# A change to a kernel

A Trainium2 kernel in raw Bass. Each change is traced through the code before it is run; then its result is given, and at the end why.

## The inputs

From the reference program:

~~~python
D_MODEL = 1024
BATCH = 1
SEQ = 1024
DEPTH = 1
DEC_BATCH = 8
DEC_SEQ = 1
PAST_LEN = 8192
PAGE_SIZE = 128
D_MIX = 2 * D_MODEL
D_SSD = D_MIX // 2
SSD_HEAD_DIM = 64
SSD_HEADS = D_SSD // SSD_HEAD_DIM
SSD_STATE = 128
SSD_GROUPS = 2
CONV_K = 4
SSD_CONV_DIM = D_SSD + 2 * SSD_GROUPS * SSD_STATE
D_MLSTM = D_MIX - D_SSD
MLSTM_HEADS = 4
MLSTM_DK = D_MLSTM // MLSTM_HEADS
MLSTM_DV = D_MLSTM // MLSTM_HEADS
CHUNK = 128
PEER_HEADS = 8
PEER_NKEYS = 128
PEER_EXPERTS = PEER_NKEYS * PEER_NKEYS
PEER_DKEY = 256
PEER_TOPK = 16
PEER_BLOCK = 256
ALPHA = (2.0 * DEPTH) ** 0.25
BETA = (8.0 * DEPTH) ** -0.25
LN_EPS = 1e-5
IN_SPLITS = (D_SSD, SSD_CONV_DIM, SSD_HEADS, D_MLSTM, D_MLSTM, D_MLSTM, MLSTM_HEADS, MLSTM_HEADS)
IN_COLS = sum(IN_SPLITS)
kernel_name = 'hybrid_ssd_mlstm_peer_step'
~~~

The reference program's inputs, by name, type and shape:

~~~text
x_prompt: float32 [1, 1024, 1024]
x_sample: float32 [8, 1, 1024]
state_ssd: float32 [1, 8, 16, 64, 128]
state_ssd_conv: float32 [1, 8, 3, 1536]
state_mlstm_c: float32 [1, 8, 4, 256, 256]
state_mlstm_n: float32 [1, 8, 4, 256]
state_mlstm_m: float32 [1, 8, 4]
state_mlstm_conv: float32 [1, 8, 3, 1024]
w_in: float32 [1, 1024, 5656]
conv_ssd_w: float32 [1, 4, 1536]
conv_ssd_b: float32 [1, 1536]
dt_bias: float32 [1, 16]
a_log: float32 [1, 16]
d_skip: float32 [1, 16]
ssd_norm_g: float32 [1, 1024]
conv_m_w: float32 [1, 4, 1024]
conv_m_b: float32 [1, 1024]
w_mq: float32 [1, 4, 256, 256]
w_mk: float32 [1, 4, 256, 256]
b_igate: float32 [1, 4]
b_fgate: float32 [1, 4]
mlstm_norm_g: float32 [1, 4, 256]
w_out: float32 [1, 2048, 1024]
ln1_g: float32 [1, 1024]
ln1_b: float32 [1, 1024]
peer_wq: float32 [1, 1024, 2048]
peer_keys: float32 [1, 8, 2, 128, 128]
peer_u: float32 [1, 16384, 1024]
peer_v: float32 [1, 16384, 1024]
ln2_g: float32 [1, 1024]
ln2_b: float32 [1, 1024]
~~~

## The kernel

This version passes the check below. Parts that the changes do not touch are left out, as marked.

~~~python
import concourse.bass as bass
from concourse import mybir
from concourse.alu_op_type import AluOpType as ALU
from contextlib import ExitStack
import numpy as np
P = 128
D = 1024
KD = D // P
SEQ = 1024
CH = 128
NCH = SEQ // CH
NSMP = 8
NTOK = SEQ + NSMP
NPAD = SEQ + CH
NH, HD, NST, NG = 16, 64, 128, 2
MH, DK = 4, 256
KT = DK // P
NCT = 20
BT0, CT0, UT0 = 8, 10, 12
PH, NK, TOPK = 8, 128, 16
NE = NK * NK
NHC = 2 * PH
# ... lines 23 to 26 left out
ALPHA = 2.0 ** 0.25
EPS = 1e-5
BIG = 1e30
# ... lines 30 to 35 stand in the diff
    def link(self, ins):
        ins.then_inc(self.sem, 1)
        self.n += 1
        self.eng.wait_ge(self.sem, self.base + self.n)
    def link_plain(self, ins):
        self.link(ins)
        self.eng.sem_inc(self.plain, 1)
def steps(eng, n, first=0):
    if first == 0:
        yield 0
    with eng.Fori(max(first, 1), n) as i:
# ... lines 47 to 53 left out
def free(eng, sem, value):
    if not isinstance(value, int) or value > 0:
        eng.wait_ge(sem, value)
def build(nc, a, o):
    f32, f32r = mybir.dt.float32, mybir.dt.float32r
    ACT = mybir.ActivationFunctionType
    def dram(name, shape, dt=f32):
        return nc.dram_tensor(name, shape, dt).ap()
    cht_d = dram("cht_d", (NCH, P, NCT, CH))
    chs_d = dram("chs_d", (P, NCT, NSMP))
    tok_d = dram("tok_d", (6, NTOK, 512))
    rows_d = dram("rows_d", (NCH, NROW, CH))
    rows_s_d = dram("rows_s_d", (NROW, NSMP))
    wp_d = dram("wp_d", (NHC, P, KD, NK))
    mixt_d = dram("mixt_d", (NPAD // CH, P, 16, CH))
    bc_d = dram("bc_d", (NSMP, 4, P))
    ych_d, pr_d = dram("ych_d", (P, 8, NSMP)), dram("pr_d", (P, 8, NSMP))
    num_d = dram("num_d", (NSMP, D))
    top = ExitStack()
    with top:
# ... lines 74 to 81 left out
        PB = top.enter_context(nc.psum_tensor("PB", [P, 8, 512], f32))
        ident = top.enter_context(nc.sbuf_tensor("ident", [P, P], f32))
        def two(b):
            return PB[:, b:b + 2, :].rearrange("p a n -> p (a n)")
        s_pre = nc.alloc_semaphore(name="scan_preloaded")
        with ExitStack() as ctx:
            def sb(name, shape, dt=f32):
                return ctx.enter_context(nc.sbuf_tensor(name, shape, dt))
            with ExitStack() as early:
                def sbe(name, shape):
                    return early.enter_context(nc.sbuf_tensor(name, shape, f32))
# ... lines 93 to 96 left out
                pre = wmq_e, wmk_e, rb_e, cht_e
# ... lines 98 to 101 left out
            with ExitStack() as tok:
                def sbt(name, shape, dt=f32):
                    return tok.enter_context(nc.sbuf_tensor(name, shape, dt))
# ... lines 105 to 196 left out
            with nc.Block() as block:
# ... lines 198 to 432 left out
                def _(act):
# ... lines 434 to 492 left out
                    for i, func in enumerate((ACT.Silu, ACT.Copy, ACT.Sigmoid)):
                        for u in range(18):
# ... lines 495 to 528 left out
                            if (i, u) in SCALED:
# ... lines 530 to 532 left out
                                for h in range(MH):
                                    last = nc.scalar.activation(hcs[n % 2][:, 2 * h:2 * h + 2, :], hcs[n % 2][:, 2 * h:2 * h + 2, :], ACT.Copy,
                                                                scale=hml[:, MH + h, n:n + 1])
# ... lines 536 to 548 left out
                def _(pool):
# ... lines 550 to 554 left out
                    def split(parts, src, half, done, n):
                        pool.sem_inc(s_go, 1)
                        nc.gpsimd.tensor_copy(parts[0][:, :, :], src).then_inc(half, 1)
                        pool.wait_ge(half, n)
                        nc.gpsimd.tensor_tensor(parts[1][:, :, :], src, parts[0][:, :, :].bitcast(f32), ALU.subtract).then_inc(done, 1)
# ... lines 560 to 579 left out
                def _(dve):
# ... lines 581 to 665 left out
                    def sample_rows():
                        dve.wait_ge(hs["cols"], 16 * 11)
                        nc.vector.tensor_tensor(hws[:, :, :], hml[:, 2 * MH:3 * MH, :], hml[:, 0:MH, :], ALU.subtract).then_inc(ms["arg"], 1)
# ... lines 669 to 701 left out
                    dve.wait_ge(hs["red"], NSMP)
                    nc.vector.tensor_tensor(hyc[:, :, :], hyc[:, :, :], hred[:, :, :], ALU.add).then_inc(hs["sum"], 1)
        end_phase()
# ... lines 705 to 719 stand in the diff
    B = NSMP
    def sb(name, shape, dt=f32):
        return ctx.enter_context(nc.sbuf_tensor(name, shape, dt))
    def sb2(name, shape):
        return [sb(f"{name}{q}", shape) for q in range(2)]
    wmq, wmk, rb, cht = pre
    sb("wmq_hold", [P, MH, KT, DK]), sb("wmk_hold", [P, MH, KT, DK])
    sb("rb_hold", [P, R_DT, CH])
    xtok, xdt, xdec, dx = (sb(n, [P, D]) for n in ("xtok", "xdt", "xdec", "dx"))
    btok = sb("btok", [P, NG * NST])
# ... lines 730 to 735 stand in the diff
    def wide(ap, n):
        return ap.unsqueeze(2).to_broadcast([ap.shape[0], ap.shape[1], n])
    gs, gm, dsk = sb("gs", [P, D]), sb("gm", [P, D]), sb("dsk", [P, NH])
# ... lines 739 to 742 left out
    cols = sb2("cols", [P, NROW])
    e_ea, e_wi, e_em = sb2("e_ea", [P, NH]), sb2("e_wi", [P, MH]), sb2("e_em", [P, MH])
    e_hd, e_wo = sb2("e_hd", [P, NH]), sb2("e_wo", [P, MH])
# ... lines 746 to 764 stand in the diff
    DVE_LINKS = 9
    def gate_y(ch, r, z, y):
        ch.link(V.tensor_tensor(y, y, z, ALU.mult))
        V.tensor_tensor_reduce(out=sq[0:r, :], in0=y, in1=y, scale=1.0 / D, scalar=EPS,
                               op0=ALU.mult, op1=ALU.add, accum_out=rs[0:r, 0:1])
# ... lines 770 to 774 left out
    def head_out(dve, ch, r, em, n, y, num, qn, den, og, meanwhile=None):
# ... lines 776 to 784 left out
        V.tensor_scalar(rs[0:r, 1:5], rs[0:r, 1:5], EPS, None, ALU.add).then_inc(s["dve_var"], 1)
# ... lines 786 to 796 left out
        V.tensor_tensor(heads(mix[0:r, D:2 * D], DK), num[:, :, 0:DK], heads(og, DK), ALU.mult).then_inc(s["dve_mix"], 1)
    def root(act, r, n):
        act.wait_ge(s["dve_var"], n + 1)
        S.activation(rs[0:r, :], rs[0:r, :], ACT.Ln).then_inc(s["act_ln"], 1)
        act.wait_ge(s["act_ln"], n + 1)
        S.activation(rs[0:r, :], rs[0:r, :], ACT.Exp, scale=-0.5).then_inc(s["act_rs"], 1)
# ... lines 803 to 807 left out
    def mix_store(act, r, n):
        act.wait_ge(s["pe_tr"], n + 1)
        free(act, s["stored"], 16 * n)
        if r < CH:
            act.wait_ge(s["pad"], 1)
        for j in range(4):
            last = S.copy(mixT[:, 4 * j:4 * j + 4, 0:r], PB[:, 4 + j, :].rearrange("p (a n) -> p a n", n=CH)[:, :, 0:r])
        last.then_inc(s["act_mt"], 1)
        act.wait_ge(s["act_mt"], n + 1)
        act.dma_start(mixt_d[n], mixT[:, :, :]).then_inc(s["stored"], 16)
    with nc.Block() as block:
        @block.sync
        def _(sp):
            for i, q in pairs():
                free(sp, s["pe_a"], i)
                sp.dma_start(rows[:, :], rows_d[i]).then_inc(s["rows"], 16)
# ... lines 824 to 826 left out
                if i == 0:
                    sp.wait_ge(s_pre, 64)
                    sp.sem_inc(s["rb"], 16)
                    sp.sem_inc(s["ch"], 16)
                    sp.sem_inc(s["wqk"], 32)
                else:
                    sp.dma_start(rb[:, :, :].rearrange("p r t -> p (r t)"), rows_d[i, 0:R_DT, :].rearrange("r t -> (r t)").partition_broadcast(P)).then_inc(s["rb"], 16)
                    free(sp, s["pe_ys"], i)
                    sp.dma_start(cht[:, :, :], cht_d[i]).then_inc(s["ch"], 16)
                if i == 0:
                    sp.dma_start(gs[:, :], a["ssd_g"].partition_broadcast(P)).then_inc(s["w"], 16)
                    sp.dma_start(gm[:, :], a["mlstm_g"].partition_broadcast(P)).then_inc(s["w"], 16)
                    sp.dma_start(dsk[:, :], a["d_skip"].partition_broadcast(P)).then_inc(s["w"], 16)
# ... lines 840 to 845 stand in the diff
                    sp.dma_start(e_ems[:, :], rows_s_d[R_MT:R_MT + MH, :].rearrange("h b -> b h"),
                                  allow_slow_non_contiguous=True).then_inc(ss["ld"], 16)
                    for dst, j in ((z_s, 0), (o_s, 4)):
                        sp.dma_start(dst[:, :].rearrange("p (j n) -> p j n", j=2),
                                     tok_d[j:j + 2, SEQ:NTOK, :].rearrange("j t n -> t j n")).then_inc(ss["ld"], 16)
                    sp.dma_start(num_s[:, :], num_d).then_inc(ss["ld"], 16)
                free(sp, s["dve_mix"], i)
                sp.sem_inc(s["passed"], 1)
                for j in (0, 4):
                    sp.dma_start(zo[:, j // 2:j // 2 + 2, :], tok_d[j:j + 2, bass.ds(i * CH, CH), :].rearrange("j t n -> t j n")).then_inc(s["zo"], 16)
            def late_w_out(n):
                sp.dma_start(wo[:, 4 * n:4 * n + 4, :], a["w_out"][:, 4 * n:4 * n + 4, :]).then_inc(s_wo[n], 16)
# ... lines 858 to 869 left out
            late_w_out(2)
            sp.wait_ge(s["pe_nx"], NCH)
# ... lines 872 to 878 stand in the diff
        def _(pe):
            def sample_start():
                pe.wait_ge(ss["ld"], 16 * 6)
                for h in range(MH):
                    for k in range(KT):
                        T.matmul(PB[0:B, 6, h:h + 1], pr[:, h * KT + k, :], onec[:, :], start=k == 0, stop=k == KT - 1)
                for j in range(8):
                    last = T.transpose(two(4)[0:B, j * P:(j + 1) * P], ych[:, j, :], ident[:, :])
                last.then_inc(ss["turned"], 1)
                pe.wait_ge(ss["kept"], 1)
            for i, q in pairs():
                free(pe, s["dve_c1"], i)
                pe.wait_ge(s["rows"], 16 * (i + 1))
                pe.sem_inc(s["passed"], 1)
# ... lines 893 to 914 left out
                pe.sem_inc(s["passed"], 1)
# ... lines 916 to 951 left out
                for h in range(MH):
                    last = T.matmul(PB[:, 4 + h, 0:DK + 1], L[:, NH + h, :], v1[:, h, :], start=True, stop=True)
                last.then_inc(s["pe_ni"], 1)
                pe.wait_ge(s["act_nx"], i + 1)
                for j in range(4):
                    last = T.matmul(PB[:, j, 0:DK + 1], kw[:, j * P:(j + 1) * P], v1[:, j // KT, :], start=True, stop=True)
                last.then_inc(s["pe_c1"], 1)
                pe.wait_ge(s["dve_num"], i + 1)
# ... lines 960 to 981 stand in the diff
            def sample_start():
                act.wait_ge(ss["ld"], 16 * 6)
                S.activation(e_ems[:, :], e_ems[:, :], ACT.Exp, scale=-1.0)
                act.wait_ge(ss["turned"], 1)
                S.copy(den_s[:, 0:4], PB[0:B, 6, 0:4])
                S.copy(y_s[:, :], two(4)[0:B, :]).then_inc(ss["kept"], 1)
            act.wait_ge(s["setup"], 1)
            for i, q in pairs():
# ... lines 990 to 995 left out
                S.copy(xtok[:, :], two(0)).then_inc(s["act_xt"], 1)
# ... lines 997 to 1005 left out
                S.activation(e_ws[q][:, :], e_ws[q][:, :], ACT.Exp).then_inc(s["act_small"], 1)
# ... lines 1007 to 1009 left out
                for h in range(NH):
                    if h == 2:
                        act.wait_ge(s["pe_bk"], i + 1)
                        free(act, s["pe_st"], i)
                        S.activation(kT[:, :, :].rearrange("p a n -> p (a n)"), two(6), ACT.Copy, scale=DK ** -0.5).then_inc(s["act_k"], 1)
                    if h == 10:
                        act.wait_ge(s["pe_b"], i + 1)
                        free(act, s["pe_nx"], i)
                        S.copy(qT[:, :, :].rearrange("p a n -> p (a n)"), two(4)).then_inc(s["act_qk"], 1)
# ... lines 1019 to 1029 left out
                for h in range(MH):
                    last = S.activation(nx[:, h, :], PB[:, h, 0:DK + 1], ACT.Copy, scale=e_wi[q][:, h:h + 1])
                last.then_inc(s["act_nx"], 1)
            root(act, P, NCH - 1)
            act.wait_ge(s["dve_c2"], NCH)
            S.copy(nst[:, :].unsqueeze(2), cst[:, :, DK:DK + 1]).then_inc(ss["nst"], 1)
            act.dma_start(o["p_ssd"], hT[:, :]).then_inc(s["outs"], 16)
            act.dma_start(o["p_c"], cst[:, :, 0:DK]).then_inc(s["outs"], 16)
            act.wait_ge(ss["nst"], 1)
            act.dma_start(o["p_n"], nst[:, :]).then_inc(s["outs"], 16)
# ... lines 1040 to 1045 stand in the diff
        def _(pool):
            G.memset(maskp[:, :], 0.0).then_inc(s["mask"], 1)
            pool.wait_ge(s["mask"], 1)
# ... lines 1049 to 1051 left out
            for i, q in pairs():
                masked_rows(pool, i)
                pool.wait_ge(s["act_xt"], i + 1)
                G.tensor_tensor(e_de[q][:, :], cols[q][:, R_NACS:R_NACS + NH], rb[:, R_NACS:R_NACS + NH, CH - 1], ALU.subtract)
                G.tensor_tensor(e_ws[q][:, :], cols[q][:, R_G:R_G + MH], rb[:, R_M:R_M + MH, CH - 1], ALU.subtract).then_inc(s["pool_arg"], 1)
# ... lines 1057 to 1061 left out
                G.tensor_tensor(heads(dx[:, :], HD), heads(xtok[:, :], HD), wide(dsk[:, :], HD), ALU.mult).then_inc(s["pool_dx"], 1)
                pool.wait_ge(s["act_small"], i + 1)
                free(pool, s["pe_hn"], i)
                G.tensor_tensor(heads(xdec[:, :], HD), heads(xdt[:, :], HD), wide(e_de[q][:, :], HD), ALU.mult).then_inc(s["pool_xdec"], 1)
# ... lines 1066 to 1069 left out
                G.tensor_tensor(heads(hT[:, :], HD), heads(hT[:, :], HD), wide(e_hd[q][:, :], HD), ALU.mult).then_inc(s["pool_hs"], 1)
            pool.wait_ge(ss["ld"], 16 * 6)
            G.tensor_tensor(o_s[:, :], o_s[:, :], gm[0:B, :], ALU.mult).then_inc(s["pool_og"], 1)
        @block.vector
        def _(dve):
# ... lines 1075 to 1079 left out
            cp = Chain(dve, c_p, 0, s["passed"])
            z = zo[:, 0:2, :].rearrange("p a n -> p (a n)")
            for i, q in pairs():
# ... lines 1083 to 1086 left out
                V.tensor_tensor(heads(xdt[:, :], HD), heads(xtok[:, :], HD), wide(cols[q][:, R_DT:R_DT + NH], HD), ALU.mult).then_inc(s["dve_xdt"], 1)
                dve.wait_ge(s["act_small"], i + 1)
                dve.wait_ge(s["pe_kk"], i + 1)
                V.tensor_tensor(heads(kw[:, :], DK), heads(two(0), DK), wide(e_ws[q][:, :], DK), ALU.mult).then_inc(s["dve_kw"], 1)
# ... lines 1091 to 1100 left out
                V.tensor_tensor(ysb[:, :], two(0), dx[:, :], ALU.add).then_inc(s["dve_y"], 1)
                dve.wait_ge(s["pe_ys"], i + 1)
                V.tensor_tensor(heads(yst[:, :], HD), heads(two(4), HD), wide(e_ea[q][:, :], HD), ALU.mult).then_inc(s["dve_ys"], 1)
                dve.wait_ge(s["pool_hs"], i + 1)
                dve.wait_ge(s["pe_hn"], i + 1)
                V.tensor_tensor(hT[:, :], hT[:, :], two(6), ALU.add).then_inc(s["dve_h"], 1)
# ... lines 1107 to 1120 left out
                head_out(dve, ch, P, e_em[q][:, :], i, ysb[:, :], num[:, :, :], num[:, :, DK], den[:, :], og[:, :])
                assert ch.n == DVE_LINKS, ch.n
            dve.wait_ge(s["dve_mix"], NCH)
            dve.wait_ge(ss["ld"], 16 * 6)
            dve.wait_ge(ss["kept"], 1)
            gate_y(cp, B, z_s[:, :], y_s[:, :])
# ... lines 1127 to 1132 stand in the diff
    X = mybir.AxisListType.X
    PB, ident, two, sem, wo, s_wo = (L_[k] for k in ("PB", "ident", "two", "sem", "wo", "s_wo"))
    mixt_d, wp_d = (L_[k] for k in ("mixt_d", "wp_d"))
    V, S, T = nc.vector, nc.scalar, nc.tensor
    GATHERED, DENSE, SAMPLE = 5, (5, 6, 7), 8
    ORDER = (0, 1, 5, 6, 2, 7, 3, 4, 8)
    PICK = {t: p for p, t in enumerate(ORDER)}
    NP = len(ORDER)
# ... lines 1141 to 1150 left out
    def dram(name, shape, dt=f32):
# ... lines 1152 to 1185 left out
    with ExitStack() as ctx:
        def sb(name, shape, dt=f32):
            return ctx.enter_context(nc.sbuf_tensor(name, shape, dt))
        with ExitStack() as first:
            first.enter_context(nc.sbuf_tensor("wo_hold", [P, 16, D], f32))
            wp = first.enter_context(nc.sbuf_tensor("wp", [P, NHC, KD, NK], f32))
        with ExitStack() as second:
            def sb2(name, shape):
                return second.enter_context(nc.sbuf_tensor(name, shape, f32))
# ... lines 1195 to 1204 left out
            xraw = sb2("xraw", [P, KD, TD])
# ... lines 1206 to 1208 left out
        uts = sb("uts", [P, 2, 2, KD, P], f32r)
# ... lines 1210 to 1212 left out
        xds = sb("xds", [P, 2, KD, TD], f32r)
        vbd += [sb(f"vbd{n}", [P, D])[:, :] for n in (4, 5, 6, 7)]
        wd, hg = sb("wd", [P, 2, TD]), sb("hg", [P, 2, TD])
        wgs = sb("wgs", [P, NSMP, NSMP])
        sb("spare", [P, 4 * TD - NSMP * NSMP])
        work = sb("work", [P, 2 * D])
        mt = sb("mt", [P, 2, 4, CH])
        x1 = sb("x1", [P, D])
        x1T = sb("x1T", [P, KD, CH])
        gb1, gb2 = sb("gb1", [P, D]), sb("gb2", [P, D])
        vals = sb("vals", [P, NHC, TOPK])
        idx = sb("idx", [P, NHC, TOPK], u32)
        idf = idx[:, :, :].bitcast(f32)
        pos = sb("pos", [P, PH, TOPK], u32)
# ... lines 1227 to 1233 stand in the diff
        res = sb("res", [P, 4, PH, TOPK])
        topv = res[:, 0, :, :]
        res_ix = res[:, 3, :, :].rearrange("p h k -> p (h k)").bitcast(u32)
        exf = sb("exf", [P, PH, TOPK])
# ... lines 1238 to 1243 stand in the diff
        dg, fold = sb("dg", [P, 2, 2, 64]), sb("fold", [P, 64])
        x1g_a, acc_a = sb("x1g", [P, D]), sb("acc", [P, D])
        st7, mv7 = sb("st7", [P, 2, 6]), sb("mv7", [P, 2])
# ... lines 1247 to 1249 left out
        acc_b = x1T[:, :, :].rearrange("p k t -> p (k t)")
        x1s = (work[:, 0:D], work[:, D:2 * D], mt[:, :, :, :].rearrange("p a j t -> p (a j t)"), x1g_a[:, :], acc_b)
# ... lines 1252 to 1277 left out
        def tok(t):
            return slice(t * CH, (t + 1) * CH)
        with nc.Block() as block:
# ... lines 1281 to 1288 stand in the diff
                    if p == 1:
                        sp.wait_ge(s["x1c"], 1)
                    free(sp, s["x1t"], p)
                    free(sp, s["x1st"], 16 * (p - 1))
                    sp.dma_start(x1[:, :], a["x_tok"][tok(ORDER[p]), :]).then_inc(s["xr"], 16)
                def wide(dst, name, done):
                    sp.dma_start(dst, a[name].partition_broadcast(P)).then_inc(done, 16)
# ... lines 1296 to 1332 left out
                def load_v(b):
                    if b < 3:
                        sp.wait_ge(s["sco"], 4 * NP)
# ... lines 1336 to 1347 left out
                        sp.wait_ge(s["ws"], 8 * (j - 1))
                    sp.dma_start(gbd[:, j % 2, :, :], gd_d[:, :, j * 256:(j + 1) * 256].rearrange("g p w -> p g w")).then_inc(s_gb[j % 2], 16)
                def load_xs(n):
# ... lines 1351 to 1365 stand in the diff
                for t in range(SD):
                    q, at = background(t)
                    p = q + 1
                    if at == 0 and q + 2 < NP:
                        load_mt(q + 2, 1)
                    if at == 6 and q + 2 < NP:
                        load_mt(q + 2, 2)
                    if at == 10 and q + 2 < NP:
                        load_mt(q + 2, 3)
                    if at == 15 and p + 1 < NP:
                        load_x(p + 1)
# ... lines 1377 to 1388 left out
                    if t == 242:
                        sp.wait_ge(s["mixg"], 4 * NP - 3)
# ... lines 1391 to 1394 left out
                    if t == 254:
                        sp.wait_ge(s["x1"], NP)
                        wide(gb1[:, :], "ln2_g", s["gl1"])
                        wide(gb2[:, :], "ln2_b", s["gl2"])
                    if t == 274:
                        sp.wait_ge(s["sco"], 4 * NP)
# ... lines 1401 to 1413 left out
                    if t == 304:
                        sp.wait_ge(s["stored"], 16)
# ... lines 1416 to 1421 left out
                for b in range(NBLK):
# ... lines 1423 to 1435 left out
                    if block_slot(b) <= 420 < block_slot(b + 1):
                        sp.wait_ge(s["pick"], NP - 1)
                        sp.wait_ge(s["mixg"], 4 * NP - 3)
# ... lines 1439 to 1441 left out
                    if block_slot(b) <= 560 < block_slot(b + 1):
# ... lines 1443 to 1445 left out
                        sp.wait_ge(s["stored"], 16 * 4)
# ... lines 1447 to 1473 left out
                    pool.sem_inc(s["passed"], 1)
# ... lines 1475 to 1486 left out
                    pool.sem_inc(s["passed"], 1)
# ... lines 1488 to 1505 left out
                    pool.sem_inc(s["passed"], 1)
                    gather((vbf if b < NB else ub)[:, b % NB, :], "peer_v", ixs[:, b:b + 1], s_vs[b])
            @block.vector
            def _(dve):
                ch = Chain(dve, c_p, 0, s["passed"])
                def norm1(p, step):
                    if step == 0:
                        dve.wait_ge(s["mixg"], 4 * p + 1)
                        dve.wait_ge(s["xr"], 16 * (p + 1))
                        V.scalar_tensor_tensor(x1[:, :], x1[:, :], ALPHA, two(2), ALU.mult, ALU.add).then_inc(s["stt"], 1)
                        dve.wait_ge(s["stt"], p + 1)
                    elif step == 1:
                        V.bn_stats(st6[:, 0, :], x1[:, 0:512])
                        ch.link_plain(V.bn_stats(st6[:, 1, :], x1[:, 512:D]))
                    elif step == 2:
                        ch.link(V.bn_aggr(mv[:, :], st6[:, :, :]))
                        V.tensor_scalar(mv[:, 1:2], mv[:, 1:2], EPS, None, ALU.add).then_inc(s["var"], 1)
                    elif step == 3:
                        dve.wait_ge(s["sq"], p + 1)
                        ch.link(V.reciprocal(mv[:, 1:2], mv[:, 1:2]))
                    elif step == 4:
                        dve.wait_ge(s["gl1"], 16)
                        V.scalar_tensor_tensor(x1[:, :], x1[:, :], mv[:, 0:1], gb1[:, :], ALU.subtract, ALU.mult).then_inc(s["mulg"], 1)
                        dve.wait_ge(s["mulg"], p + 1)
                    else:
                        dve.wait_ge(s["gl2"], 16)
                        V.scalar_tensor_tensor(x1[:, :], x1[:, :], mv[:, 1:2], gb2[:, :], ALU.mult, ALU.add).then_inc(s["x1"], 1)
# ... lines 1533 to 1538 left out
                    dve.sem_inc(s["passed"], 1)
# ... lines 1540 to 1557 left out
                def pick(p, part, step):
# ... lines 1559 to 1608 left out
                    else:
                        V.scalar_tensor_tensor(exf[:, hs, :], res[:, 0, hs, :], float(NK), res[:, 1, hs, :], ALU.mult, ALU.add).then_inc(s["hf"], 1)
# ... lines 1611 to 1623 left out
                def norm2(r, step):
# ... lines 1625 to 1629 left out
                    elif step == 2:
                        ch.link(V.bn_aggr(mv7[:, :], st7[:, :, :]))
                        V.tensor_scalar(mv7[:, 1:2], mv7[:, 1:2], EPS, None, ALU.add).then_inc(s["yvar"], 1)
# ... lines 1633 to 1635 left out
                    elif step == 7:
                        dve.wait_ge(s["gl1"], 32)
                        V.scalar_tensor_tensor(y, y, mv7[:, 0:1], gb1[:, :], ALU.subtract, ALU.mult).then_inc(s["ymul"], 1)
                        dve.wait_ge(s["ymul"], r + 1)
                    elif step == 12:
                        dve.wait_ge(s["gl2"], 32)
                        V.scalar_tensor_tensor(y, y, mv7[:, 1:2], gb2[:, :], ALU.mult, ALU.add).then_inc(s["y"], 1)
                def add_sums(r):
                    dve.wait_ge(s["pv"], min((r + 1) * CH, PE_ROWS) // 2)
                    if r < 2:
                        V.scalar_tensor_tensor(acc[r], x1g[r], ALPHA, two(0), ALU.mult, ALU.add).then_inc(s["ysum"], 1)
                    else:
                        V.tensor_tensor(acc[r], acc[r], two(0), ALU.add).then_inc(s["ysum"], 1)
# ... lines 1649 to 1666 left out
                def u_low(b, x):
                    dve.wait_ge(s["utc"], 2 * b + x + 1)
                    V.tensor_tensor(uts[:, b % 2, 1, 4 * x:4 * x + 4, :].rearrange("p k e -> p (k e)"), PB[:, 7, :],
                                    uts[:, b % 2, 0, 4 * x:4 * x + 4, :].rearrange("p k e -> p (k e)").bitcast(f32), ALU.subtract).then_inc(s["utl"], 1)
                dve.wait_ge(s["iou"], 1)
                V.tensor_copy(iof[:, :], iou).then_inc(s["iota"], 1)
                dve.wait_ge(s["iota"], 1)
                V.memset(ones4[:, :], TOPK - 1)
                V.tensor_tensor(fold[:, :], ident[:, 0:64], ident[:, 64:128], ALU.add)
# ... lines 1676 to 1684 stand in the diff
                    pick(0, 0, step)
                for t in range(SLOTS):
                    c, h, k = t // CH, t % CH // TOPK, t % TOPK
# ... lines 1688 to 1720 left out
                    if t in ACC0:
                        n = ACC0[t]
                        if n == 3:
                            dve.wait_ge(s["sco"], 4 * NP)
                            dve.wait_ge(s["xtst"], 16 * ND)
                        if n in (2, 4):
                            dve.wait_ge(s["stored"], 16 * {2: 2, 4: 3}[n])
                        dve.wait_ge(s_xg[(n - 1) % 2], 16 * ((n + 1) // 2))
                        V.tensor_scalar(acc[n], x1g[n], ALPHA, None, ALU.mult).then_inc(s["acc0"], 1)
# ... lines 1730 to 1733 left out
                    for v in v_rows(t):
                        if v >= PE_ROWS:
# ... lines 1736 to 1739 left out
                            V.scalar_tensor_tensor(y, vbf[:, v % NB, :], wg[:, hv % 2, col:col + 1], y, ALU.mult, ALU.add).then_inc(s["ax"], 1)
# ... lines 1741 to 1756 left out
                    if t == 316:
# ... lines 1758 to 1760 left out
                        dve.wait_ge(s["sco"], 4 * NP)
# ... lines 1762 to 1778 left out
                for d in range(ND):
# ... lines 1780 to 1784 left out
                    V.tensor_scalar(mvd[:, d, 1:2], mvd[:, d, 1:2], EPS, None, ALU.add).then_inc(s["yvar"], 1)
                for d in range(ND):
# ... lines 1787 to 1789 left out
                    V.scalar_tensor_tensor(x1d[:, d, :], x1d[:, d, :], mvd[:, d, 1:2], gb2[:, :], ALU.mult, ALU.add).then_inc(s["y"], 1)
# ... lines 1791 to 1797 left out
                V.tensor_scalar(mv[0:r, 1:2], mv[0:r, 1:2], EPS, None, ALU.add).then_inc(s["yvar"], 1)
# ... lines 1799 to 1801 left out
                V.scalar_tensor_tensor(x1[0:r, :], x1[0:r, :], mv[0:r, 1:2], gb2[0:r, :], ALU.mult, ALU.add).then_inc(s["y"], 1)
            @block.scalar
            def _(act):
                def evac_scores(p, n):
                    act.wait_ge(s["sco"], 4 * p + n + 1)
                    if p:
                        act.wait_ge(s["hf"], parts_before(p - 1) + (n // 2 if p > 1 else n) + 1)
                    S.copy(work[:, n * 512:(n + 1) * 512], PB[:, 4 + n, :]).then_inc(s["scc"], 1)
                def root1(p):
                    act.wait_ge(s["var"], p + 1)
                    S.activation(mv[:, 1:2], mv[:, 1:2], ACT.Sqrt).then_inc(s["sq"], 1)
# ... lines 1813 to 1815 left out
                def evac_x1(p):
                    act.wait_ge(s["x1t"], p + 1)
                    free(act, s["sco"], 4 * p)
                    if p:
                        free(act, s["xtst"], 16 * sum(ORDER[n] in DENSE for n in range(p)))
                    S.copy(x1T[:, :, :].rearrange("p k t -> p (k t)"), two(6)).then_inc(s["x1tc"], 1)
                def exp(p, part):
# ... lines 1823 to 1825 left out
                    S.activation(gates_of(p)[:, hs, :], gates_of(p)[:, hs, :], ACT.Exp).then_inc(s["exp0"], 1)
                def store_y(r):
                    act.wait_ge(s["y"], r + 1)
                    if r < GATHERED:
                        act.dma_start(o["y"][tok(r), :], acc[r]).then_inc(s["stored"], 16)
                    else:
                        act.dma_start(o["y"][tok(r), :], x1d[:, r - GATHERED, :]).then_inc(s["stored"], 16)
                def one_hots(q):
# ... lines 1834 to 1841 left out
                    for x in range(on_dve(q), 4):
                        last = S.activation(oha[:, q % 2, x, :], away[:, x - 1, :], ACT.Relu,
                                            scale=itn[:, d, t0 + x:t0 + x + 1], bias=it[:, d, 2, t0 + x:t0 + x + 1])
                    last.then_inc(s["ohx"], 1)
                def evac_gates(q):
# ... lines 1847 to 1851 left out
                    S.copy(stag[:, g % 2, :, t0:t0 + 4], PB[:, 2 + q % 2, :].rearrange("p (b t) -> p b t", t=4)).then_inc(s["gev"], 1)
# ... lines 1853 to 1855 left out
                def evac_ut(b, x):
# ... lines 1857 to 1861 left out
                            act.wait_ge(s_gst[n], 16 * (NG32 // 2))
                    S.copy(uts[:, b % 2, 0, 4 * x:4 * x + 4, :].rearrange("p k e -> p (k e)"), PB[:, 7, :]).then_inc(s["utc"], 1)
                def dense_gelu(b):
# ... lines 1865 to 1872 stand in the diff
                for t in range(SLOTS):
                    q, at = background(t)
# ... lines 1875 to 1895 left out
                    if q + 1 < NP:
                        if at == (4 if q else 11):
                            root1(q + 1)
                        if at == (12 if q else 16):
                            act.wait_ge(s["x1"], q + 2)
                            act.dma_start(x1_d[tok(ORDER[q + 1]), :], x1[:, :]).then_inc(s["x1st"], 16)
                        if at == (14 if q else 17):
                            evac_x1(q + 1)
                        if at == 16 and ORDER[q + 1] in DENSE:
                            act.wait_ge(s["x1tc"], q + 2)
                            act.dma_start(xt_d[DENSE.index(ORDER[q + 1])], x1T[:, :, :]).then_inc(s["xtst"], 16)
# ... lines 1907 to 1920 left out
                    if t in (244, 245, 246):
# ... lines 1922 to 1924 left out
                        S.activation(itn[:, d, :], PB[:, 2 + d % 2, 2 * HK:3 * HK], ACT.Copy, scale=-1.0).then_inc(s["pkc"], 1)
# ... lines 1926 to 1931 left out
                    if t == 284:
                        act.wait_ge(s["xdl"], 16 * ND)
                        S.copy(xds[:, 0, :, :], xraw[:, :, :]).then_inc(s["xdh"], 1)
# ... lines 1935 to 1957 left out
                root2(NCH, mv[0:NSMP, 1:2])
                act.wait_ge(s["y"], NCH + 1)
                act.dma_start(o["y"][SEQ:NTOK, :], x1[0:NSMP, :]).then_inc(s["stored"], 16)
                act.wait_ge(s["stored"], 16 * (NCH + 1))
# ... lines 1962 to 1968 stand in the diff
                        free(pe, s["stt"], p)
                    for h in range(2):
                        last = T.matmul(PB[:, 2 + h, :], mt[:, m % 2, j % 4, :], wo[:, j, h * 512:(h + 1) * 512], start=j == 0, stop=j == 15)
                    if j % 4 == 3:
                        last.then_inc(s["mixg"], 1)
                def transposes(p):
                    pe.wait_ge(s["x1"], p + 1)
                    free(pe, s["scc"], 4 * p)
                    pe.sem_inc(s["passed"], 1)
                    for j in range(KD):
                        last = T.transpose(PB[:, 6 + j // 4, (j % 4) * CH:(j % 4 + 1) * CH], x1[:, j * P:(j + 1) * P], ident[:, :])
                    last.then_inc(s["x1t"], 1)
                def score(p, i):
                    n, kk = i // KD, i % KD
                    if p == 0 and kk == 0:
                        pe.wait_ge(s_wp[n], 16 * 4)
                    if i == 0:
                        pe.wait_ge(s["x1tc"], p + 1)
                    last = T.matmul(PB[:, 4 + n, :].rearrange("p (h n) -> p h n", h=4), x1T[:, kk, :], wp[:, 4 * n:4 * n + 4, kk, :],
                                    start=kk == 0, stop=kk == KD - 1)
                    if kk == KD - 1:
                        last.then_inc(s["sco"], 1)
                def block_transposes(b, x):
                    if x == 0:
                        pe.wait_ge(s_ub[b % 4], 16 * (b // 4 + 1))
# ... lines 1994 to 1996 left out
                    pe.sem_inc(s["passed"], 1)
                    for j in range(4):
                        last = T.transpose(PB[:, 7, j * P:(j + 1) * P], ubd[b % 4][:, (4 * x + j) * P:(4 * x + j + 1) * P], ident[:, :])
                    last.then_inc(s["ut"], 1)
                def block_u(b, x):
# ... lines 2002 to 2006 left out
                    for k in range(4 * x, 4 * x + 4):
                        for n, (ul, xl) in enumerate(((0, 0), (0, 1), (1, 0))):
                            last = T.matmul(PB[:, 6, 0:TD], uts[:, b % 2, ul, k, :], xds[:, xl, k, :],
                                            start=(k, n) == (0, 0), stop=(k, n) == (KD - 1, 2))
                    if x == 1:
                        last.then_inc(s["g1"], 1)
                def block_v(b):
# ... lines 2014 to 2018 left out
                    for d in range(ND):
                        for n in range(2):
                            last = T.matmul(PB[:, 2 * d + n, :], wd[:, b % 2, d * CH:(d + 1) * CH], vbd[b % 8][:, n * 512:(n + 1) * 512],
# ... lines 2022 to 2037 stand in the diff
                        if v < PE_ROWS and v % 2:
                            c, n, v0 = v // CH, v // 2, v - 1
# ... lines 2040 to 2044 left out
                            for x in range(2):
                                for g in range(2):
                                    last = T.matmul(PB[64 * g:64 * g + 64, x, :], dg[:, n % 2, g, :], vbf[:, (v0 + g) % NB, x * 512:(x + 1) * 512],
# ... lines 2048 to 2070 left out
                    if t in (243, 244, 245):
                        d = t - 243
                        if d == 0:
                            pe.wait_ge(s["stt"], NP)
# ... lines 2075 to 2077 left out
                        pe.sem_inc(s["passed"], 1)
# ... lines 2079 to 2092 left out
                    if t == 314:
                        pe.wait_ge(s["pick"], NP - 1)
                        pe.wait_ge(s["scc"], 4 * NP)
                        pe.sem_inc(s["passed"], 1)
                        T.transpose(PB[:, 7, 0:NSMP], exf[0:NSMP, :, :].rearrange("p h k -> p (h k)"), ident[0:NSMP, 0:NSMP])
                        T.transpose(PB[:, 7, NSMP:2 * NSMP], res[0:NSMP, 2, :, :].rearrange("p h k -> p (h k)"), ident[0:NSMP, 0:NSMP]).then_inc(s["tr"], 1)
# ... lines 2099 to 2121 left out
def kernel(x_prompt, x_sample, state_ssd, state_ssd_conv, state_mlstm_c, state_mlstm_n, state_mlstm_m,
# ... lines 2123 to 2165 left out
    outs = {"y": (NTOK, D), "conv_p": (NCT, P, 3), "conv_s": (NCT, P, 3, NSMP), "p_ssd": (P, D),
# ... lines 2167 to 2174 left out
    for name, shape in outs.items():
# ... lines 2176 to 2191 left out
~~~

## The check

Each version is built for the chip and then run in the instruction-level simulator with its race detector on. The run must end, and the outputs must be finite and agree with the reference within bounds. A version can fail by a data race, a semaphore race, a deadlock, NaN or inf, wrong values, a read of memory that it has not written, or a refusal by the build. The simulator fills memory that was never written with NaN and refuses most reads of bytes that still belong to an earlier tile.

## Change 1, to the kernel above

~~~diff
--- before.py
+++ after.py
@@ -30,6 +30,7 @@
 NEG = -3e38
 R_NACS, R_M, R_WLOG, R_DT, R_G, R_MT, NROW = 0, 16, 20, 24, 40, 44, 48
 NB = 4
+LATE_GAP = (160384 - 107136) // 4
 class Chain:
     def __init__(self, eng, sem, base=0, plain=None):
         self.eng, self.sem, self.base, self.plain, self.n = eng, sem, base, plain, 0
@@ -705,15 +706,18 @@
         s_wo = [nc.alloc_semaphore(name=f"w_out{n}") for n in range(4)]
         with ExitStack() as late:
             wo = late.enter_context(nc.sbuf_tensor("wo", [P, 16, D], f32))
-            mt0 = late.enter_context(nc.sbuf_tensor("mt0", [P, 12, CH], f32))
+            wp0 = late.enter_context(nc.sbuf_tensor("wp_first", [P, 4, KD, NK], f32))
+            mt0 = late.enter_context(nc.sbuf_tensor("mt0", [P, 16, CH], f32))
+            late.enter_context(nc.sbuf_tensor("late_gap", [P, LATE_GAP], f32))
+            first = [late.enter_context(nc.sbuf_tensor(n, [P, D], f32)) for n in ("x1_first", "x1T_first", "ln_g_first", "ln_b_first")]
         with ExitStack() as ctx:
-            build_scan(nc, a, o, ctx, sem, PB, ident, two, wo, s_wo, s_pre, pre, mt0, cht_d, chs_d, ych_d, pr_d, num_d, tok_d, rows_d, rows_s_d, mixt_d)
+            build_scan(nc, a, o, ctx, sem, PB, ident, two, wo, s_wo, s_pre, pre, wp0, mt0, first, wp_d, cht_d, chs_d, ych_d, pr_d, num_d, tok_d, rows_d, rows_s_d, mixt_d)
         end_phase()
         build_peer(nc, a, o, locals())
 def pairs():
     for i in range(NCH):
         yield i, i % 2
-def build_scan(nc, a, o, ctx, sem, PB, ident, two, wo, s_wo, s_pre, pre, mt0, cht_d, chs_d, ych_d, pr_d, num_d, tok_d, rows_d, rows_s_d, mixt_d):
+def build_scan(nc, a, o, ctx, sem, PB, ident, two, wo, s_wo, s_pre, pre, wp0, mt0, first, wp_d, cht_d, chs_d, ych_d, pr_d, num_d, tok_d, rows_d, rows_s_d, mixt_d):
     f32 = mybir.dt.float32
     ACT = mybir.ActivationFunctionType
     V, S, G, T = nc.vector, nc.scalar, nc.gpsimd, nc.tensor
@@ -730,6 +734,7 @@
     sb("low_gap", [P, 4 * P - NG * NST])
     sb("cht_hold", [P, NCT, CH])
     qT, kT = sb("qT", [P, MH * KT, CH]), sb("kT", [P, MH * KT, CH])
+    sb("wp_first_hold", [P, 4, KD, NK])
     L = sb("L", [P, NH + MH, CH])
     def heads(ap, n):
         return ap.rearrange("p (h n) -> p h n", n=n)
@@ -746,19 +751,24 @@
     e_de, e_ws = sb2("e_de", [P, NH]), sb2("e_ws", [P, MH])
     kw = sb("kw", [P, D])
     hT, cst, nst = sb("hT", [P, D]), sb("cst", [P, MH * KT, DK + 1]), sb("nst", [P, MH * KT])
+    den = sb("den", [P, 8])
+    stt, mv, rs = sb("stt", [P, MH, 6]), sb("mv", [P, MH, 2]), sb("rs", [P, 5])
+    pr, ych = sb("pr", [P, 8, B]), sb("ych", [P, 8, B])
+    e_ems, den_s = sb("e_ems", [B, MH]), sb("den_s", [B, 8])
+    st0, mv0 = sb("st0", [P, 2, 6]), sb("mv0", [P, 2])
+    z_s, o_s = sb("z_s", [B, D]), sb("o_s", [B, D])
+    sb("first_gap", [P, 760])
+    sb("first_hold", [P, 4 * D])
     ysb, yst, sq, og = (sb(n, [P, D]) for n in ("ysb", "yst", "sq", "og"))
     nx, num = sb("nx", [P, MH, DK + 1]), sb("num", [P, MH, DK + 1])
-    den = sb("den", [P, 8])
-    stt, mv, rs = sb("stt", [P, MH, 6]), sb("mv", [P, MH, 2]), sb("rs", [P, 5])
     mix, mixT = sb("mix", [P, 2 * D]), sb("mixT", [P, 16, CH])
-    pr, ych = sb("pr", [P, 8, B]), sb("ych", [P, 8, B])
-    e_ems, den_s = sb("e_ems", [B, MH]), sb("den_s", [B, 8])
-    z_s, o_s, y_s, num_s = (sb(n, [B, D]) for n in ("z_s", "o_s", "y_s", "num_s"))
+    y_s, num_s = sb("y_s", [B, D]), sb("num_s", [B, D])
+    x1e, x1Te, g1e, b1e = first
     s = {n: sem("scan_" + n) for n in (
         "w wqk setup mask rows ch rb v zo pe_a pe_b pe_bk act_k pe_kk pe_st pe_tr pe_y pe_ys pe_hn pe_ni pe_nx pe_c1 pe_c2 "
         "act_xt act_small act_l act_qk act_l2 act_mt act_nx pool_l pool_arg pool_xdec pool_dx pool_hs pool_og "
         "dve_xdt dve_kw dve_mm dve_att dve_y dve_ys dve_h dve_num dve_var act_ln act_rs dve_c1 dve_c2 dve_mix "
-        "outs stored passed pad mt0").split()}
+        "outs stored passed pad mt0 mix0 x0 ln0 wp0 var0 ln_0 rs0 sum0 mul0 x1_0 x1t_0 x1tc_0 sc0").split()}
     ss = {n: sem("smp_" + n) for n in (
         "ld turned kept nst").split()}
     c_d, c_p = sem("dve_chain_scan"), sem("dve_chain_smp")
@@ -840,6 +850,12 @@
                 free(sp, s["pe_c2"], i)
                 for j in range(2):
                     sp.dma_start(v1[:, 2 * j:2 * j + 2, 0:DK], tok_d[2 + j, bass.ds(i * CH, CH), :].rearrange("t (h n) -> t h n", n=DK)).then_inc(s["v"], 16)
+                if i == 2:
+                    for j in range(4):
+                        sp.dma_start(wp0[:, j, :, :], wp_d[j]).then_inc(s["wp0"], 16)
+                    sp.dma_start(x1e[:, :], a["x_tok"][0:CH, :]).then_inc(s["x0"], 16)
+                    for dst, name in ((g1e, "ln1_g"), (b1e, "ln1_b")):
+                        sp.dma_start(dst[:, :], a[name].partition_broadcast(P)).then_inc(s["ln0"], 16)
                 if i == 0:
                     sp.dma_start(pr[:, :, :], pr_d).then_inc(ss["ld"], 16)
                     sp.dma_start(ych[:, :, :], ych_d).then_inc(ss["ld"], 16)
@@ -872,7 +888,7 @@
             late_w_out(3)
             sp.wait_ge(s["pe_ni"], NCH)
             sp.wait_ge(s["stored"], 16)
-            sp.dma_start(mt0[:, :, :], mixt_d[0, :, 0:12, :]).then_inc(s["mt0"], 16)
+            sp.dma_start(mt0[:, :, :], mixt_d[0]).then_inc(s["mt0"], 16)
             sp.wait_ge(s["mt0"], 16)
             sp.wait_ge(s_wo[3], 16)
         @block.tensor
@@ -960,22 +976,36 @@
                 for j in range(4, 8):
                     last = T.matmul(PB[:, j, 0:DK + 1], kw[:, j * P:(j + 1) * P], v1[:, j // KT, :], start=True, stop=True)
                 last.then_inc(s["pe_c2"], 1)
-            pe.wait_ge(s["dve_c2"], NCH)
             def first_mix(j):
                 if j % 4 == 0:
                     pe.wait_ge(s_wo[j // 4], 16)
                 for h in range(2):
-                    T.matmul(PB[:, 2 + h, :], mt0[:, j, :], wo[:, j, h * 512:(h + 1) * 512], start=j == 0, stop=False)
+                    last = T.matmul(PB[:, 2 + h, :], mt0[:, j, :], wo[:, j, h * 512:(h + 1) * 512], start=j == 0, stop=j == 15)
+                return last
+            pe.wait_ge(s["dve_c1"], NCH)
             pe.wait_ge(s["mt0"], 16)
-            for j in range(3):
+            for j in range(4):
                 first_mix(j)
             mix_transposes(pe, P, NCH - 1)
-            for j in range(3, 9):
+            for j in range(4, 12):
                 first_mix(j)
             pe.wait_ge(s["act_mt"], NCH)
             mix_transposes(pe, B, NCH)
-            for j in range(9, 12):
-                first_mix(j)
+            for j in range(12, 16):
+                last = first_mix(j)
+            last.then_inc(s["mix0"], 1)
+            pe.wait_ge(s["act_mt"], NCH + 1)
+            pe.wait_ge(s["x1_0"], 1)
+            for j in range(KD):
+                last = T.transpose(two(6)[:, j * CH:(j + 1) * CH], x1e[:, j * P:(j + 1) * P], ident[:, :])
+            last.then_inc(s["x1t_0"], 1)
+            pe.wait_ge(s["wp0"], 64)
+            pe.wait_ge(s["x1tc_0"], 1)
+            for k in range(KD):
+                last = T.matmul(PB[:, 4, :].rearrange("p (h n) -> p h n", h=4), x1Te[:, k * CH:(k + 1) * CH], wp0[:, :, k, :],
+                                start=k == 0, stop=k == KD - 1)
+            last.then_inc(s["sc0"], 1)
+            pe.wait_ge(s["sc0"], 1)
         @block.scalar
         def _(act):
             S.preload_act_table_set("natural_log_exp_and_others")
@@ -1040,6 +1070,12 @@
             mix_store(act, P, NCH - 1)
             root(act, B, NCH)
             mix_store(act, B, NCH)
+            act.wait_ge(s["var0"], 1)
+            S.activation(mv0[:, 1:2], mv0[:, 1:2], ACT.Ln).then_inc(s["ln_0"], 1)
+            act.wait_ge(s["ln_0"], 1)
+            S.activation(mv0[:, 1:2], mv0[:, 1:2], ACT.Exp, scale=-0.5).then_inc(s["rs0"], 1)
+            act.wait_ge(s["x1t_0"], 1)
+            S.copy(x1Te[:, :], two(6)).then_inc(s["x1tc_0"], 1)
             act.wait_ge(s["outs"], 48)
             act.wait_ge(s["stored"], 16 * (NCH + 1))
         @block.gpsimd
@@ -1127,6 +1163,21 @@
             head_out(dve, cp, B, e_ems[:, :], NCH, y_s[:, :], heads(num_s[:, :], DK), den_s[:, 0:4], den_s[:, :], o_s[:, :])
             dve.wait_ge(s["stored"], 16 * NCH)
             V.memset(mixT[:, :, :], 0.0).then_inc(s["pad"], 1)
+            dve.wait_ge(s["mix0"], 1)
+            dve.wait_ge(s["x0"], 16)
+            dve.wait_ge(s["ln0"], 32)
+            V.scalar_tensor_tensor(x1e[:, :], x1e[:, :], ALPHA, two(2), ALU.mult, ALU.add).then_inc(s["sum0"], 1)
+            dve.wait_ge(s["sum0"], 1)
+            for n in range(2):
+                last = V.bn_stats(st0[:, n, :], x1e[:, n * 512:(n + 1) * 512])
+            cp.link_plain(last)
+            cp.link(V.bn_aggr(mv0[:, :], st0[:, :, :]))
+            V.tensor_scalar(mv0[:, 1:2], mv0[:, 1:2], EPS, None, ALU.add).then_inc(s["var0"], 1)
+            V.scalar_tensor_tensor(x1e[:, :], x1e[:, :], mv0[:, 0:1], g1e[:, :], ALU.subtract, ALU.mult).then_inc(s["mul0"], 1)
+            dve.wait_ge(s["mul0"], 1)
+            dve.wait_ge(s["rs0"], 1)
+            V.scalar_tensor_tensor(x1e[:, :], x1e[:, :], mv0[:, 1:2], b1e[:, :], ALU.mult, ALU.add).then_inc(s["x1_0"], 1)
+            dve.wait_ge(s["x1_0"], 1)
 def build_peer(nc, a, o, L_):
     f32, f32r, u32 = mybir.dt.float32, mybir.dt.float32r, mybir.dt.uint32
     ACT = mybir.ActivationFunctionType
@@ -1227,7 +1278,6 @@
         pa = sb("pa", [P, PH, TOPK], u32)
         paf = (pos[:, :, :].bitcast(f32), pa[:, :, :].bitcast(f32))
         iof = sb("iof", [P, P])
-        iou = work[:, 0:P].bitcast(mybir.dt.int32)
         starts = sb("starts", [P, TOPK])
         io = iof[:, 0:TOPK]
         ones4 = sb("ones4", [P, TOPK], u32)
@@ -1238,6 +1288,7 @@
         sg = sb("sg", [P, PH])
         st6, mv = sb("st6", [P, 2, 6]), sb("mv1", [P, 2])
         ub, vbf = sb("ub", [P, NB, D]), sb("vbf", [P, NB, D])
+        iou = vbf[:, 0, 0:P].bitcast(mybir.dt.int32)
         gix = [sb(f"gix{n}", [P, 2, PH, TOPK]) for n in range(2)]
         gixv = [sb(f"gixv{n}", [P, HK], u32)[:, :] for n in range(2)]
         hid, wg, wgv = sb("hid", [P, 2, TOPK]), sb("wg", [P, 2, TOPK]), sb("wgv", [P, 2, TOPK])
@@ -1281,8 +1332,8 @@
             @block.sync
             def _(sp):
                 def load_mt(p, g):
-                    m = 4 * p + g - 3
-                    free(sp, s["mixg"], m - 1)
+                    m = 4 * (p - 1) + g
+                    free(sp, s["mixg"], m)
                     sp.dma_start(mt[:, m % 2, :, :],
                                  mixt_d[ORDER[p], :, 4 * g:4 * g + 4, :]).then_inc(s_mt[m % 2], 16)
                 def load_x(p):
@@ -1351,15 +1402,18 @@
                     sp.dma_start(x1s[n % len(x1s)], x1_d[SEQ + n, :].partition_broadcast(P)).then_inc(s_xs[n % len(x1s)], 16)
                 def load_wp(j):
                     sp.dma_start(wp[:, j, :, :], wp_d[j]).then_inc(s_wp[j // 4], 16)
-                load_mt(0, 3)
-                load_x(0)
-                wide(gb1[:, :], "ln1_g", s["gl1"])
-                wide(gb2[:, :], "ln1_b", s["gl2"])
+                sp.sem_inc(s["xr"], 16)
+                sp.sem_inc(s["gl1"], 16)
+                sp.sem_inc(s["gl2"], 16)
                 load_mt(1, 0)
-                for j in range(NHC):
+                for j in range(4, 8):
                     load_wp(j)
                 load_mt(1, 1)
+                for j in range(8, 12):
+                    load_wp(j)
                 load_x(1)
+                for j in range(12, 16):
+                    load_wp(j)
                 load_mt(1, 2)
                 load_mt(1, 3)
                 load_mt(2, 0)
@@ -1676,9 +1730,8 @@
                 for n, first_of in enumerate((0, 16, 32, 40, 48, 52, 56, 60, 64, 66, 68, 70, 72, 74, 76, 78)):
                     last = V.memset(starts[:, n:n + 1], float(first_of))
                 ch.link(last)
-                for step in range(6):
-                    norm1(0, step)
-                dve.wait_ge(s["x1"], 1)
+                for name in ("stt", "var", "mulg", "x1"):
+                    dve.sem_inc(s[name], 1)
                 V.tensor_copy(x1g_a[:, :], x1[:, :]).then_inc(s["x1c"], 1)
                 dve.wait_ge(s["x1c"], 1)
                 for step in range(8):
@@ -1865,8 +1918,8 @@
                     act.wait_ge(s["g1"], b + 1)
                     free(act, s["ws"], b - 1)
                     S.activation(hg[:, b % 2, :], PB[:, 6, 0:TD], ACT.Gelu).then_inc(s["hgs"], 1)
-                root1(0)
-                evac_x1(0)
+                act.sem_inc(s["sq"], 1)
+                act.sem_inc(s["x1tc"], 1)
                 evac_scores(0, 0)
                 evac_scores(0, 1)
                 exp(0, 0)
@@ -1962,7 +2015,7 @@
             @block.tensor
             def _(pe):
                 def mix(p, j):
-                    m = 4 * p + j // 4 - 3
+                    m = 4 * (p - 1) + j // 4
                     if j % 4 == 0:
                         pe.wait_ge(s_mt[m % 2], 16 * (m // 2 + 1))
                     if j == 0:
@@ -2022,16 +2075,15 @@
                                             start=b == 0, stop=b == NBLK - 1)
                         if d == ND - 1 or b == NBLK - 1:
                             last.then_inc(s["g2"], 1)
-                pe.wait_ge(s_wo[3], 16)
+                for name in ("mixg", "x1t", "sco"):
+                    pe.sem_inc(s[name], 1)
+                for n in range(1, 4):
+                    for j in range(4 * n - 4, 4 * n):
+                        mix(1, j)
+                    for i in range(KD * n, KD * n + KD):
+                        score(0, i)
                 for j in range(12, 16):
-                    mix(0, j)
-                transposes(0)
-                for i in range(16):
-                    score(0, i)
-                for j in range(16):
                     mix(1, j)
-                for i in range(16, 32):
-                    score(0, i)
                 for t in range(SD):
                     q, at = background(t)
                     for v in v_rows(t):
~~~

### Trace

1. Hunks in order.
- `LATE_GAP` = 53248/4 = 13312 floats.
- `late` gains `wp_first`, a 16-block `mt0`, a gap and four [P, D] tiles. `build_scan` takes `wp0`, `first`, `wp_d`.
- Scan layout gains `wp_first_hold`, `first_gap`, `first_hold`, `st0` and `mv0`; small tiles move. 13 new semaphores.
- SP at `i == 2` loads `wp0`, `x1e`, `g1e`, `b1e`. `mt0` loads whole.
- PE finishes tile 0's mix (banks 2, 3), transposes x1 (banks 6, 7) and scores key blocks 0 to 3 (bank 4).
- ACT: Ln/Exp root and the x1T copy. DVE: residual and layer norm.
- Peer: `iou` moves to `vbf`; mix index `m` is rebased; tile 0's steps become `sem_inc`s; PE interleaves mix(1) with score(0, 8..31).

2. Do the late addresses meet the peer's? Take the base B. `wo` is 65536 bytes, `wp_first` 16384, `mt0` 8192, so the end is B + 90112. With end 107136, B = 17024. The four tiles start at 107136 + 53248 = 160384. In the peer, `wo_hold` + `wp` end at 17024 + 131072 = 148096. `work` (8192) and `mt` (4096) precede `x1`, giving 160384 if `work` starts at 148096. Printed tiles from `uts` to `spare` sum to 69632 with TD = 384; the remaining 61440 is 15 × 4096, in lines left out. `x1`, `x1T`, `gb1`, `gb2` follow in the order of `first`. `wp[:, 0:4]` starts at 82560, as `wp_first` does. The numbers are consistent.

3. Does the scan protect them? Low tiles: 8192·2 + 12288 + 16384 + 1024 + 1024 + 10240 + 8192 = 65536, so `wp_first_hold` sits exactly at 82560. `L` then starts at 98944, and `mt0` (8192 bytes) covers `L[:, 0:16]`. Its load follows `sp.wait_ge(s["pe_ni"], NCH)`, which is on the last reader of `L`; matmuls complete in order.

4. `first_hold` must be at 160384. From 109184: `gs`, `gm`, `dsk` 8256; column tiles about 900; `kw`, `hT` 8192; `cst` 8224; `nst` through `mv0` about 830; `z_s`, `o_s` 8192; gap 3040. About 13.5 KB remains for lines 739 to 742, which fits `zo` (8192), `v1` (4112), `rows` and a few small tiles. The exact sum cannot be formed.

5. Space: 160384 + 16384 + 16384 (`ysb` to `og`) + about 8256 (`nx`, `num`) + 16384 + 8192 = 225984. The partition has 229376. Since B already contains 16384 plus `ident` and a little more, the scratch appears to be counted in B. 3392 bytes remain.

6. PE now waits `dve_c1` and no longer `dve_c2`. First mixes touch banks 2 and 3 only, which `dve_c1` frees. Do the transposes into banks 4 to 7 overrun the c2 reads? `mix_transposes(pe, P, NCH - 1)` has its waits left out; the operand `mix` must come from `dve_mix`, which `head_out` raises last in DVE's iteration, after c2 in a strict FIFO queue. No printed line shows an escape.

7. Tile 0's mix: `start=j == 0, stop=j == 15`, j = 0..3, 4..11, 12..15, each once. Intervening transposes are in other banks. `mix0` rises on the last, and DVE reads `two(2)` after it. The pad memset precedes `mix0`'s wait, and ACT's `mix_store(B)` needs only `pad`, so no cycle arises.

8. Norm: sum → `sum0` wait → two `bn_stats` → linked aggregate → +EPS → `var0`. DVE then reads `mv0[:, 0:1]` while ACT writes column 1, disjoint bytes. The last step waits `mul0` and `rs0`. Ln then Exp with scale −0.5 gives 1/sqrt(var + eps), the same quantity as sqrt and reciprocal.

9. Banks 6 and 7 are written after `act_mt` ≥ NCH + 1 and `x1_0`; ACT copies after `x1t_0`; scores go to bank 4 after `x1tc_0` and `wp0` ≥ 64, [P,4,128] against [P,4,128]. Each DMA wait is for its full total (16, 32, 64). `wp_d` is read one phase earlier; no scan signature handed it over before, so it is written before that `end_phase()`. Its store's completion wait is in lines left out.

10. Peer mix counts. PE raises `mixg` to 1. Group m raises it to m + 2. Reuse of slot m%2 needs group m−2 done, which is value m: `free(sp, s["mixg"], m)`. m=0 none, m=1 value 1, m=2 value 2, m=4 value 4. `s_mt` waits: m=0 → 16, m=2 → 32. End total 1 + 32 = 33 = 4·NP − 3. `norm1(1)` waits 5, right.

11. Other bases: `sco` 1 + 3 = 4, which `evac_x1(1)` awaits. `stt`, `var`, `mulg`, `x1`, `sq`, `x1tc`, `x1t` are 1; `xr`, `gl1`, `gl2` 16. `norm1(1)` wants `xr` 32, which only `load_x(1)` completes. `score(0, 8)` waits `s_wp[1]`; `s_wp[0]` is never needed because the wait occurs only at p = 0.

12. Deadlock? SP reaches `load_x(1)`, needing `x1c` and `x1t`. DVE's copy needs only the pool's iota. PE meanwhile does mix group 0, score n=1 (`wp` 4..7 already issued), group 1, score n=2 (8..11 issued). Group 2 needs `load_mt(1, 2)`, issued after `load_x(1)` and `mixg` ≥ 2. No cycle.

13. `iou`: `evac_scores(0, 0)` writes `work` at once, so the old location would race with DVE's iota copy. `vbf` is written next by gathers, whose indices descend from DVE picks after that copy. Closed.

14. `x1`, `x1T`, `gb1`, `gb2` and `wp[:, 0:4]` are read in the peer though written under the `_first` names. Is that refused? Raw tensors are only addresses, and the bytes were written and are untouched since. Earlier code always carried the original handle across phases (`pre`, `wo`), so this is the least supported access. If ownership by name were enforced, the first read, `V.tensor_copy(x1g_a[:, :], x1[:, :])` or `score(0, 8)`, would be refused. The Trainium skill does not say.

15. Weighing: counts, banks and printed addresses agree, and no race or cycle was found. The riskiest access is the peer's read of `x1`/`wp` through new tensors; it closes by the address match of 160384 and 82560. The forecast is a pass, with a read of another tile's bytes as the main alternative.

Verdict before the run: it passes the check (chance of passing: 70 in 100).

### Result

The version read memory that it had not written, or went out of bounds.

~~~text
RuntimeError: Attempt to read data for sbuf tensor x1 (id: 180) accessed memory that's potentially conflicting with
  - x1_first (line 712, 
~~~

## Trying a fix

Step 14's alternative occurred: matching addresses do not transfer ownership. Read through `x1` (id 180), tile 0's bytes still belong to `x1_first` (line 712); the message is cut there. `x1T`, `gb1`, `gb2` and `wp[:, 0:4]` repeat the slip, so the peer needs the writing handles.

~~~diff
--- before.py
+++ after.py
@@ -1269,7 +1269,7 @@
         work = sb("work", [P, 2 * D])
         mt = sb("mt", [P, 2, 4, CH])
-        x1 = sb("x1", [P, D])
-        x1T = sb("x1T", [P, KD, CH])
-        gb1, gb2 = sb("gb1", [P, D]), sb("gb2", [P, D])
+        sb("peer_first_hold", [P, 4 * D])
+        x1, x1T, gb1, gb2 = L_["first"]
+        x1T = x1T[:, :].rearrange("p (k t) -> p k t", t=CH)
         vals = sb("vals", [P, NHC, TOPK])
         idx = sb("idx", [P, NHC, TOPK], u32)
@@ -2038,5 +2038,6 @@
                     if i == 0:
                         pe.wait_ge(s["x1tc"], p + 1)
-                    last = T.matmul(PB[:, 4 + n, :].rearrange("p (h n) -> p h n", h=4), x1T[:, kk, :], wp[:, 4 * n:4 * n + 4, kk, :],
+                    keys = L_["wp0"][:, :, kk, :] if n == 0 else wp[:, 4 * n:4 * n + 4, kk, :]
+                    last = T.matmul(PB[:, 4 + n, :].rearrange("p (h n) -> p h n", h=4), x1T[:, kk, :], keys,
                                     start=kk == 0, stop=kk == KD - 1)
                     if kk == KD - 1:
~~~

Every peer access to the four tiles and to key blocks 0 to 3 now uses the handle that the scan wrote, as `wo` already does. The hold keeps the same 16384 bytes, so no later address moves, and no semaphore count changes. The risks are a left-out line that needs `x1T` as a tensor rather than a view, an address that does not match exactly, and a later fault that this read stopped from showing. A pass is likelier. Chance of passing: 77 in 100.

The patched version passed the check.

The run confirms that reading through the writing handles satisfies the check; the patched version was not run on a chip. On the matching addresses that the trace worked out, each operand and wait stays as it was, so the patch quiets the ownership check rather than changing what the program does. It gives up no overlap and no part of the change. The `wp0` hunk was not tested alone, and uses in left-out lines remain unseen.

## Why change 1 failed

The deciding rule comes from the stated check: most reads of bytes that still belong to an earlier tile are refused, even when the address matches. Before the change `load_x(0)`, the two `wide` loads, `evac_x1(0)` and `load_wp(j)` wrote these bytes in the peer under the names that read them.

Assuming that the addresses coincide as intended, a chip would read the right bytes, since by the Trainium skill's SBUF page an operand is a start address with steps and counts.

The trace in hindsight. Step 14 reached the exact pair, naming `x1` and the `tensor_copy`, but set it aside with "Raw tensors are only addresses, and the bytes were written and are untouched since". That describes a chip, but the check also follows which tile owns the bytes. The printed code pointed the same way: `wmq, wmk, rb, cht = pre` and `wo` cross phases by handle beside `_hold` tensors. Step 15 then closed the risk by an address match, which does not change which tensor owns the bytes.

Step 2's match was partly circular: 61440 bytes of unseen tiles were inferred from the target 160384. Step 7's "needs only `pad`" leaves out the waits of `mix_store` on `pe_tr` and `stored`; what raises those two comes before `mix0`, so its finding of no cycle stands.

To carry over. When a change hands SBUF data from one phase to the next at a fixed address, check that the later phase reads through the handle that wrote it. This checker refuses most reads through a new tensor of bytes that an earlier tensor wrote, unless those bytes are first written through the new one.
